# Hybrid decoder layer with three mixers and a routed mixture of experts

A Trainium2 kernel in raw Bass, and a series of changes to it. Each change is traced through the code, then its result is given.

One block gives SP, Pool, ACT, DVE and PE their own instruction streams, and counted semaphores such as `unit_ps`, `xn_dve` and `xg_act` order them. PE transposes and multiplies into the eight banks of `ps`, while ACT and DVE evacuate those banks into SBUF, following the shared `walk` list through the mixer phase. The mixer outputs are projected and added into `x1`, then a second norm, a router and a shared expert run for two token tiles. Routed experts are processed in pairs of 64 slots: PE gathers token chunks that ACT and DVE copy into `xg`, runs gate, up and down matmuls with ring-buffered weights, and scatters the result into the four `ACC` banks. Four pairs share one gathered `xg` buffer, and two such buffers alternate.

## The inputs

The reference program's inputs, by name, type and shape:

~~~text
x: float32 [1, 256, 1024]
mem: float32 [1, 256, 1024]
norm_mix_g: float32 [1, 1024]
norm_mem_g: float32 [1, 1024]
w_in: float32 [1, 1024, 2304]
conv_w: float32 [1, 4, 256]
conv_b: float32 [1, 256]
w_rgate: float32 [1, 4, 64, 64]
b_rgate: float32 [1, 256]
w_igate: float32 [1, 4, 64, 64]
b_igate: float32 [1, 256]
lru_lambda: float32 [1, 256]
w_mem_kv: float32 [1, 1024, 512]
q_norm_g: float32 [1, 64]
k_norm_g: float32 [1, 64]
g_out_sb: float32 [1, 512]
g_out_rg: float32 [1, 256]
g_out_ca: float32 [1, 256]
w_out: float32 [1, 1024, 1024]
norm_ffn_g: float32 [1, 1024]
w_router: float32 [1, 1024, 64]
router_bias: float32 [1, 64]
w_gate_e: float32 [1, 64, 1024, 256]
w_up_e: float32 [1, 64, 1024, 256]
w_down_e: float32 [1, 64, 256, 1024]
w_gate_sh: float32 [1, 1024, 256]
w_up_sh: float32 [1, 1024, 256]
w_down_sh: float32 [1, 256, 1024]
~~~

## The kernel

This version passes the check below. Parts that the changes do not touch are left out, as marked.

~~~python
import concourse.bass as bass
from concourse import mybir
from contextlib import ExitStack
def hybrid_decoder_layer(
    nc: bass.Bass,
    x, mem, norm_mix_g, norm_mem_g, w_in, conv_w, conv_b, w_rgate, b_rgate, w_igate, b_igate, lru_lambda,
    w_mem_kv, q_norm_g, k_norm_g, g_out_sb, g_out_rg, g_out_ca, w_out, norm_ffn_g, w_router, router_bias,
    w_gate_e, w_up_e, w_down_e, w_gate_sh, w_up_sh, w_down_sh, out,
):
    F32, F32R, BF16, I32 = mybir.dt.float32, mybir.dt.float32r, mybir.dt.bfloat16, mybir.dt.int32
    ALU = mybir.AluOpType
    ACT = mybir.ActivationFunctionType
    AX = mybir.AxisListType
    P = 128
    _, SEQ, D = x.shape
    NT = SEQ // P
    KD = D // P
    HD = 64
    SB, RG, CA = 512, 256, 256
    SB_HEADS, CA_HEADS = SB // HD, CA // HD
    NE, GROUPS, DE = w_router.shape[2], 8, w_gate_e.shape[3]
    EG = NE // GROUPS
    KH = DE // P
    SLOTS = 64
    PAIRS = NE // 2
    EPS = 1e-6
    HUGE = 3.0e38
    SCALE = HD ** -0.5
    RING = 4
    KB = 1024
# ... lines 31 to 36 left out
    def at(name, offset, shape, dt=F32):
        return nc.alloc_sbuf_tensor_at(name, shape, dt, offset=offset)
    class Space:
        def __init__(self, offset):
            self.offset = offset
# ... lines 42 to 80 left out
    NZ = 3 * P
# ... lines 82 to 119 left out
    S = [rt(f"S{b}", [P, SEQ], F32R) for b in range(2)]
# ... lines 121 to 147 left out
    MIX, MEM, GOUT, CW, CB, BR, BI, LAM, QN, KN = 0, 8, 16, 24, 32, 34, 36, 38, 40, 41
    with ExitStack() as ctx:
        ps = ctx.enter_context(nc.psum_tensor("ps", [P, 8, 512], F32))
        U, T, Y, ACC = 0, 1, (2, 3), (4, 5, 6, 7)
# ... lines 152 to 164 left out
        ) = [ctx.enter_context(nc.semaphore(name)) for name in """
# ... lines 166 to 177 left out
        wA_loaded = [ctx.enter_context(nc.semaphore(f"wA_loaded{g}")) for g in range(4)]
        wR_loaded = [ctx.enter_context(nc.semaphore(f"wR_loaded{g}")) for g in range(3)]
        gu_loaded = [ctx.enter_context(nc.semaphore(f"gu_loaded{i}")) for i in range(RING)]
        d_loaded = [ctx.enter_context(nc.semaphore(f"d_loaded{i}")) for i in range(RING)]
        block = ctx.enter_context(nc.Block())
        owner = ["act" if n % 2 == 0 else "dve" for n in range(18)]
        owner += ["dve", "dve", "act", "act"] + ["act"] * 4 + ["dve"] * 5 + [None, None] + ["dve"] * 2
        walk = [("unit", n) for n in range(8)] + [("memT", 0)]
        for i in range(1, 15):
            walk.append(("unit", 7 + i))
            if i <= 8:
                walk.append(("z", i - 1))
            if 3 <= i <= 10:
                walk.append(("t", i - 3))
# ... lines 192 to 196 left out
        SUMS = (26, 33, 34)
        projections = [(g, t, half) for gs, ts in (((0,), (0, 1)), ((1, 2), (0,)), ((1, 2), (1,)))
                       for g in gs for t in ts for half in range(2)]
        ACT_K, DVE_K = [0, 1, 4, 5], [2, 3, 6, 7]
        def freed(eng, n):
            count = owner[:n + 1].count(owner[n])
            eng.wait_ge(unit_act if owner[n] == "act" else unit_dve, count)
        def slot(j):
            return (j + 1) % RING
        def fills(it, j):
            return 4 * it + (j + 1) // RING + 1
# ... lines 208 to 213 left out
            def cols(c, n):
                return w_in[0][:, c:c + n].rearrange("(k p) n -> p k n", p=P)
            sp.dma_start(x_in[:], x[0].rearrange("(t p) d -> p t d", p=P)).then_inc(x_loaded, 16)
            def rows(v, n):
                return v.rearrange("(a p) -> a p", a=n)
# ... lines 219 to 270 left out
        def _(pool):
            chain = [0]
            def link(ins):
                chain[0] += 1
                ins.then_inc(pool_chain, 1)
                pool.wait_ge(pool_chain, chain[0])
            def diagonal(t, value_off, cmp, lo, n):
                return pool.affine_select(out=t, in_=t, compare_op=cmp, fill=value_off, base=lo, pattern=[[-1, n]],
                                          channel_multiplier=1)
# ... lines 280 to 315 left out
            link(pool.tensor_tensor(y_sq[:, 0:2, :], y_sq[:, 0:2, :], y_sq[:, 2:4, :], ALU.add))
            pool.tensor_tensor(y_sq[:, 0, :], y_sq[:, 0, :], y_sq[:, 1, :], ALU.add).then_inc(ysum_pool, 1)
            pool.wait_ge(unit_ps, 26)
            pool.dma_start(g_ffn[:], norm_ffn_g[0].partition_broadcast(P)).then_inc(gffn_loaded, 16)
            for k in (4, 6):
                pool.wait_ge(ysq_act, k + 2)
                pool.tensor_tensor(y_sq[:, k, :], y_sq[:, k, :], y_sq[:, k + 1, :], ALU.add).then_inc(ysum_pool, 1)
            pool.wait_ge(s_gu_ps, 2)
            link(pool.memset(yhi[:].bitcast(F32), 0.0))
            link(pool.memset(ylo[:].bitcast(F32), 0.0))
            pool.memset(S[1][:].bitcast(F32), 0.0).then_inc(zeroed, 1)
        @block.scalar
        def _(act):
            chain = [0]
            def link(ins):
                chain[0] += 1
                ins.then_inc(act_chain, 1)
                act.wait_ge(act_chain, chain[0])
            def squares(src, col, n0):
                for t in range(NT):
                    if n0 + t:
                        act.wait_ge(ssq_act, n0 + t)
                    nc.scalar.activation(ca_sq[:].rearrange("p a t c -> p (a t c)"), src[:, t, :], ACT.Square,
                                         accum_out=stat[:, col + t:col + t + 1]).then_inc(ssq_act, 1)
            def root(col, n):
                act.wait_ge(xn_dve, n)
                nc.scalar.activation(stat[:, col + 2:col + 4], stat[:, col + 2:col + 4], ACT.Sqrt).then_inc(std_act, 1)
            act.wait_ge(consts, 1)
            nc.scalar.activation(stat[:, 14:15], stat[:, 14:15], ACT.Sqrt).then_inc(act_chain, 1)
            chain[0] += 1
            act.wait_ge(x_loaded, 16)
            squares(x_in, 0, 0)
            root(0, 1)
            for w, t in ((w_rgate, wg_r), (w_igate, wg_i)):
                wv = w[0].rearrange("(j two) c d -> two c j d", two=2)
                for half in range(2):
                    act.dma_start(t[half * HD:(half + 1) * HD], wv[half]).then_inc(wg_loaded, 16)
            act.wait_ge(vec_dve, 1)
            for k in ACT_K:
                act.wait_ge(xT_ps, k // 2 + 1)
                nc.scalar.mul(hT[:, k, :], ps[:, 4 + k // 2, k % 2 * SEQ:(k % 2 + 1) * SEQ], vec[:, MIX + k:MIX + k + 1]).then_inc(xT_act, 1)
            act.wait_ge(mem_loaded, 16)
            squares(mem_in, 4, 2)
            root(4, 4)
            act.wait_ge(lam_dve, 1)
            nc.scalar.activation(lam[:, 1, :], lam[:, 0, :], ACT.Exp).then_inc(lam_act, 1)
            def evac(n):
                act.wait_ge(unit_ps, n + 1)
                b = ps[:, n % 4, :]
                if n < 8:
                    nc.scalar.copy(qk[:, n, :], b[:, 0:SEQ]).then_inc(unit_act, 1)
                elif n < 10:
                    nc.scalar.copy(v_sb[:, n - 8, :], b).then_inc(unit_act, 1)
                elif n < 12:
                    nc.scalar.copy(ca_raw[:, 0, n - 10, :], b[:, 0:CA]).then_inc(unit_act, 1)
                elif n < 14:
                    link(nc.scalar.copy(v_ca[:, n - 12, :], b[:, CA:2 * CA]))
                    nc.scalar.copy(ca_raw[:, 1, n - 12, :], b[:, 0:CA]).then_inc(unit_act, 1)
                elif n < 16:
                    nc.scalar.copy(xpad[:, n - 14, 3:3 + SEQ], b[:, 0:SEQ]).then_inc(unit_act, 1)
                elif n < 18:
                    nc.scalar.copy(gate[:, n - 16, :], b[:, 0:SEQ]).then_inc(unit_act, 1)
                else:
                    dst, bias = (rg_r, BR) if n == 20 else (rg_i, BI)
                    link(nc.scalar.activation(dst[:, 0, :], b[:, 0:SEQ], ACT.Sigmoid, bias=vec[:, bias:bias + 1]))
                    nc.scalar.activation(dst[:, 1, :], b[:, SEQ:2 * SEQ], ACT.Sigmoid,
                                         bias=vec[:, bias + 1:bias + 2]).then_inc(unit_act, 1)
            def evac_x2T(t):
                act.wait_ge(x2T_ps, 2 * t + 1)
                nc.scalar.copy(xn2T[:, 0:4, t * P:(t + 1) * P],
                               ps[:, 2 * t, :].rearrange("p (k q) -> p k q", k=4)).then_inc(x2T_act, 1)
            def square_and_gain(k):
                nc.scalar.activation(y_sq[:, k, :], yT[:, k, :], ACT.Square).then_inc(ysq_act, 1)
                nc.scalar.mul(yT[:, k, :], yT[:, k, :], vec[:, GOUT + k:GOUT + k + 1]).then_inc(yg_act, 1)
            for kind, n in walk:
                if kind == "unit" and owner[n] == "act":
                    evac(n)
                elif kind == "memT":
                    for k in ACT_K:
                        act.wait_ge(memT_ps, k // 2 + 1)
                        nc.scalar.mul(memT[:, k, :], ps[:, 4 + k // 2, k % 2 * SEQ:(k % 2 + 1) * SEQ],
                                      vec[:, MEM + k:MEM + k + 1]).then_inc(memT_act, 1)
                elif kind == "z":
                    act.wait_ge(z_ps, n + 1)
# ... lines 400 to 404 left out
                elif kind == "t":
                    act.wait_ge(wT_ps, n + 1)
                    nc.scalar.copy(wT[n % 2][:], ps[:, 6, 0:NZ]).then_inc(wT_act, 1)
                elif kind == "ca_norm":
                    act.wait_ge(ca_ss_dve, 1)
# ... lines 410 to 439 left out
            for g in range(3):
                if g:
                    for i in range(2):
                        act.wait_ge(yrg_dve if g == 1 else oca_dve, i + 1)
                        square_and_gain(2 + 2 * g + i)
                freed(act, SUMS[g])
                nc.scalar.activation(g_rs[:, g, :], g_rs[:, g, :], ACT.Sqrt).then_inc(g_rt_act, 1)
            for t in range(NT):
                act.wait_ge(x1_dve, 8 + 4 * t)
                act.wait_ge(ssq_act, 4 + t)
                nc.scalar.activation(ps[:, 4 + 2 * t:6 + 2 * t, :], x1[:, t, :].rearrange("p (a b) -> p a b", a=2),
                                     ACT.Square, accum_out=stat[:, t:t + 1]).then_inc(ssq_act, 1)
                act.wait_ge(xn_dve, 7 + 2 * t)
                nc.scalar.activation(stat[:, 2 + t:3 + t], stat[:, 2 + t:3 + t], ACT.Sqrt).then_inc(std_act, 1)
                evac_x2T(t)
            for t in range(NT):
                act.wait_ge(rt_ps, t + 1)
                nc.scalar.activation(score[:, t, :], ps[:, 4 + t, 0:NE], ACT.Sigmoid).then_inc(score_act, 1)
                act.wait_ge(s_gu_ps, t + 1)
                nc.scalar.activation(s_sg[:, t, :], ps[:, t, 0:DE], ACT.Silu).then_inc(s_sg_act, 1)
            for t in range(NT):
                nc.scalar.copy(xhi[:, t], xn2[:, t]).then_inc(split_act, 1)
            for i in range(KD // 2):
                act.wait_ge(gather_ps, 2 * i + 1)
                nc.scalar.copy(xg[0][:, 2 * i, :], ps[:, Y[0], :]).then_inc(xg_act, 1)
            def overflow(p):
                lo = nc.scalar.value_load(cum[0:1, bass.ds(2 * p, 1)], min_val=0, max_val=NE)
                hi = nc.scalar.value_load(cum[0:1, bass.ds(2 * p + 2, 1)], min_val=0, max_val=NE)
                with nc.scalar.If(hi > lo):
                    with nc.scalar.Fori(lo, hi) as j:
                        act.wait_ge(ov_gather_ps, 2 * j + 1)
                        nc.scalar.copy(ov_xg[:, 0:4, :], ps[:, Y[0], :].rearrange("p (a b) -> p a b", a=4)).then_inc(ov_xg_act, 1)
                        act.wait_ge(ov_pt_ps, j + 1)
                        nc.scalar.copy(ov_S[:], ps[:, T, 0:SEQ]).then_inc(ov_S_act, 1)
                        act.wait_ge(ov_gu_ps, 2 * j + 3)
                        act.wait_ge(h_dve, p + 1)
# ... lines 476 to 504 left out
        def _(dve):
            chain = [0]
            def link(ins):
                chain[0] += 1
                ins.then_inc(dve_chain, 1)
                dve.wait_ge(dve_chain, chain[0])
            def mean_eps(col, n_ssq):
                dve.wait_ge(ssq_act, n_ssq)
                nc.vector.tensor_scalar(stat[:, col + 2:col + 4], stat[:, col:col + 2], 1.0 / D, EPS, ALU.mult,
                                        ALU.add).then_inc(xn_dve, 1)
            def scale_rows(src, dst, col, n_std):
                dve.wait_ge(std_act, n_std)
                link(nc.vector.reciprocal(stat[:, col + 2:col + 4], stat[:, col + 2:col + 4]))
                for t in range(NT):
                    nc.vector.tensor_scalar(dst[:, t, :], src[:, t, :], stat[:, col + 2 + t:col + 3 + t], None,
                                            ALU.mult).then_inc(xn_dve, 1)
            mean_eps(0, 2)
            scale_rows(x_in, xn, 0, 1)
            dve.wait_ge(vec_ps, 1)
            nc.vector.tensor_copy(vec[:], ps[:, 3, 0:42]).then_inc(vec_dve, 1)
            dve.wait_ge(vec_dve, 1)
            for k in DVE_K:
                dve.wait_ge(xT_ps, k // 2 + 1)
                nc.vector.tensor_scalar(hT[:, k, :], ps[:, 4 + k // 2, k % 2 * SEQ:(k % 2 + 1) * SEQ], vec[:, MIX + k:MIX + k + 1], None,
                                        ALU.mult).then_inc(xT_dve, 1)
            mean_eps(4, 4)
            scale_rows(mem_in, memn, 4, 2)
            link(nc.vector.tensor_scalar(lam[:, 2, :], vec[:, LAM:LAM + 2], -1.0, None, ALU.mult))
            nc.vector.tensor_tensor(lam[:, 0, :], vec[:, LAM:LAM + 2], lam[:, 2, :], ALU.min).then_inc(lam_dve, 1)
            def log1p():
                dve.wait_ge(lam_act, 1)
                e = lam[:, 1, :]
                link(nc.vector.tensor_scalar(lam[:, 3, :], e, 2.0, None, ALU.add))
                link(nc.vector.reciprocal(lam[:, 3, :], lam[:, 3, :]))
                link(nc.vector.tensor_tensor(lam[:, 3, :], e, lam[:, 3, :], ALU.mult))
                link(nc.vector.tensor_tensor(lam[:, 4, :], lam[:, 3, :], lam[:, 3, :], ALU.mult))
                terms = 9
                link(nc.vector.tensor_scalar(lam[:, 5, :], lam[:, 4, :], 2.0 / (2 * terms + 1), 2.0 / (2 * terms - 1),
                                             ALU.mult, ALU.add))
                for n in range(terms - 2, -1, -1):
                    link(nc.vector.tensor_tensor(lam[:, 5, :], lam[:, 5, :], lam[:, 4, :], ALU.mult))
                    link(nc.vector.tensor_scalar(lam[:, 5, :], lam[:, 5, :], 2.0 / (2 * n + 1), None, ALU.add))
                link(nc.vector.tensor_tensor(lam[:, 5, :], lam[:, 5, :], lam[:, 3, :], ALU.mult))
                link(nc.vector.tensor_scalar(lam[:, 6, :], lam[:, 2, :], 0.0, None, ALU.max))
                link(nc.vector.tensor_tensor(lam[:, 6, :], lam[:, 6, :], lam[:, 5, :], ALU.add))
                nc.vector.tensor_scalar(lam[:, 7, :], lam[:, 6, :], -8.0, None, ALU.mult).then_inc(lam_dve, 1)
            def evac(n):
                dve.wait_ge(unit_ps, n + 1)
                b = ps[:, n % 4, :]
                if n < 8:
                    dst, src = qk[:, n, :], b[:, 0:SEQ]
                elif n < 10:
                    dst, src = v_sb[:, n - 8, :], b
                elif n < 12:
                    dst, src = ca_raw[:, 0, n - 10, :], b[:, 0:CA]
                elif n < 14:
                    link(nc.vector.tensor_copy(v_ca[:, n - 12, :], b[:, CA:2 * CA]))
                    dst, src = ca_raw[:, 1, n - 12, :], b[:, 0:CA]
                elif n < 16:
                    dst, src = xpad[:, n - 14, 3:3 + SEQ], b[:, 0:SEQ]
                elif n < 18:
                    dst, src = gate[:, n - 16, :], b[:, 0:SEQ]
                else:
                    j = n - 18
                    nc.vector.tensor_scalar(qkca[:, 2 * j:2 * j + 2, :], b.rearrange("p (c q) -> p c q", c=2),
                                            vec[:, QN + j:QN + j + 1], None, ALU.mult).then_inc(unit_dve, 1)
                    return
                nc.vector.tensor_copy(dst, src).then_inc(unit_dve, 1)
# ... lines 573 to 589 left out
                link(nc.vector.tensor_tensor(rg_g[:], gate[:], gate[:], ALU.mult))
                link(nc.vector.tensor_scalar(rg_g[:], rg_g[:], 0.044715, 1.0, ALU.mult, ALU.add))
                nc.vector.tensor_tensor(rg_g[:], rg_g[:], gate[:], ALU.mult).then_inc(gelu_dve, 1)
            for kind, n in walk:
                if kind == "unit" and owner[n] == "dve":
                    evac(n)
                elif kind == "memT":
                    for k in DVE_K:
                        dve.wait_ge(memT_ps, k // 2 + 1)
                        nc.vector.tensor_scalar(memT[:, k, :], ps[:, 4 + k // 2, k % 2 * SEQ:(k % 2 + 1) * SEQ],
                                                vec[:, MEM + k:MEM + k + 1], None, ALU.mult).then_inc(memT_dve, 1)
                elif kind == "z":
                    if n == 0:
                        dve.wait_ge(zeroed, 1)
                    dve.wait_ge(mask_pool, 4 * n + 4)
                    b = n % 2
                    kp, rs = keep[b], rest[b]
                    nc.vector.tensor_tensor_scan(rs[:, 0:P][:, ::-1], kp[:, 0:P][:, ::-1], zeros[:, 0:P], 1.0,
                                                 ALU.mult, ALU.add).then_inc(dve_chain, 1)
                    nc.vector.tensor_tensor_scan(rs[:, P + 1:NZ + 1][:, ::-1], kp[:, P:NZ][:, ::-1], zeros[:], 1.0,
                                                 ALU.mult, ALU.add).then_inc(dve_chain, 1)
                    chain[0] += 2
                    dve.wait_ge(dve_chain, chain[0])
# ... lines 613 to 665 left out
            def residual(u):
                g, t, half = projections[u]
                if t == 0 and half == 0:
                    dve.wait_ge(g_rt_act, g + 1)
                    link(nc.vector.reciprocal(g_rs[:, g, :], g_rs[:, g, :]))
                dve.wait_ge(wo_ps, u + 1)
                if g:
                    dve.wait_ge(x1_dve, projections.index((g - 1, t, half)) + 1)
                c = slice(half * 512, (half + 1) * 512)
                nc.vector.scalar_tensor_tensor(x1[:, t, c], ps[:, ACC[2 * t + half], :], g_rs[:, g, t:t + 1], x1[:, t, c],
                                               ALU.mult, ALU.add).then_inc(x1_dve, 1)
# ... lines 677 to 710 left out
            def second_norm(t):
                dve.wait_ge(ssq_act, 5 + t)
                rms = stat[:, 2 + t:3 + t]
                nc.vector.tensor_scalar(rms, stat[:, t:t + 1], 1.0 / D, EPS, ALU.mult, ALU.add).then_inc(xn_dve, 1)
                dve.wait_ge(std_act, 3 + t)
                link(nc.vector.reciprocal(rms, rms))
                dve.wait_ge(gffn_loaded, 16)
                nc.vector.scalar_tensor_tensor(xn2[:, t], x1[:, t, :].rearrange("q (p k) -> q k p", k=KD), rms,
                                               g_ffn[:].rearrange("q (p k) -> q k p", k=KD), ALU.mult,
                                               ALU.mult).then_inc(xn_dve, 1)
            def evac_x2T(t):
                dve.wait_ge(x2T_ps, 2 * t + 2)
                nc.vector.tensor_copy(xn2T[:, 4:8, t * P:(t + 1) * P],
                                      ps[:, 2 * t + 1, :].rearrange("p (k q) -> p k q", k=4)).then_inc(x2T_dve, 1)
            def route(t):
                dve.wait_ge(score_act, t + 1)
                link(nc.vector.tensor_tensor(choice[:, t, :], score[:, t, :], rbias[:], ALU.add))
                for g in range(GROUPS):
                    nc.vector.max(top8[:, t, g, :], choice[:, t, g * EG:(g + 1) * EG]).then_inc(dve_chain, 1)
                chain[0] += GROUPS
                dve.wait_ge(dve_chain, chain[0])
                link(nc.vector.tensor_tensor(grp[:, t, 0:GROUPS], top8[:, t, :, 0], top8[:, t, :, 1], ALU.add))
                link(nc.vector.memset(grp[:, t, 12:16], -HUGE))
                link(nc.vector.max(gtop[:, t, :], grp[:, t, :]))
                link(nc.vector.match_replace(grep[:, t, :], gtop[:, t, :], grp[:, t, :], -HUGE))
                link(nc.vector.tensor_tensor(grep[:, t, 0:GROUPS], grep[:, t, 0:GROUPS], grp[:, t, 0:GROUPS], ALU.is_equal))
                link(nc.vector.tensor_scalar(grp[:, t, 0:GROUPS], grep[:, t, 0:GROUPS], -1.0, 1.0, ALU.mult, ALU.add))
                link(nc.vector.tensor_scalar(grep[:, t, 0:GROUPS], grep[:, t, 0:GROUPS], -HUGE, None, ALU.mult))
                cg = cand[:, t, :].rearrange("p (g e) -> p g e", g=GROUPS)
                taken = grp[:, t, 0:GROUPS].unsqueeze(2).to_broadcast([P, GROUPS, EG])
                off = grep[:, t, 0:GROUPS].unsqueeze(2).to_broadcast([P, GROUPS, EG])
                link(nc.vector.tensor_tensor(cg, choice[:, t, :].rearrange("p (g e) -> p g e", g=GROUPS), taken, ALU.mult))
                link(nc.vector.tensor_tensor(cg, cg, off, ALU.add))
                link(nc.vector.max(gtop[:, t, :], cand[:, t, :]))
                link(nc.vector.match_replace(repl[:, t, :], gtop[:, t, :], cand[:, t, :], HUGE))
                link(nc.vector.tensor_scalar(repl[:, t, :], repl[:, t, :], HUGE, None, ALU.is_equal))
                nc.vector.tensor_copy(picked[:, t, :], repl[:, t, :]).then_inc(route_dve, 1)
            def shared_hidden(t):
                dve.wait_ge(s_sg_act, t + 1)
                nc.vector.tensor_tensor(s_h[:, t].rearrange("q k p -> q p k"), s_sg[:, t, :].rearrange("q (p k) -> q p k", k=KH),
                                        ps[:, t, DE:2 * DE].rearrange("q (p k) -> q p k", k=KH), ALU.mult).then_inc(s_h_dve, 1)
            second_norm(0)
            residual(8)
            residual(9)
            evac_x2T(0)
            residual(10)
            residual(11)
            second_norm(1)
            dve.wait_ge(rb_loaded, 16)
            dve.wait_ge(consts, 3)
            evac_x2T(1)
            for t in range(NT):
                route(t)
                shared_hidden(t)
            dve.wait_ge(count_ps, 1)
            link(nc.vector.scalar_tensor_tensor(posm[:], ps[:, 3, 0:NT * NE].rearrange("p (t e) -> p t e", t=NT), 1.0,
                                                repl[:], ALU.add, ALU.mult))
            dve.wait_ge(s_hT_ps, 1)
            nc.vector.tensor_copy(s_hT[:], ps[:, 2, :].rearrange("p (k t) -> p k t", k=KH)).then_inc(s_hT_dve, 1)
            def build_pick(o, buf):
                for t in range(NT):
# ... lines 772 to 780 left out
            link(nc.vector.tensor_tensor(cr[:, 1, 0:NE], cr[:, 1, 0:NE], cr[:, 2, 0:NE], ALU.add))
            link(nc.vector.tensor_tensor_scan(cr[:, 0, 1:NE + 1], cr[:, 1, 0:NE], cr[:, 3, 0:NE], 0.0, ALU.add, ALU.add))
            nc.vector.tensor_copy(cum[:], cr[:, 0, :]).then_inc(cum_dve, 1)
            for t in range(NT):
                dve.wait_ge(split_act, t + 1)
                nc.vector.tensor_tensor(xlo[:, t], xn2[:, t], xhi[:, t].bitcast(F32), ALU.subtract).then_inc(split_dve, 1)
            link(nc.vector.tensor_tensor(gatew[:], repl[:], score[:], ALU.mult))
            link(nc.vector.reduce_sum(stat[:, 4:6], gatew[:], AX.X))
            link(nc.vector.tensor_scalar(stat[:, 4:6], stat[:, 4:6], 1e-20, None, ALU.add))
            link(nc.vector.reciprocal(stat[:, 4:6], stat[:, 4:6]))
            for t in range(NT):
                link(nc.vector.tensor_scalar(gatew[:, t, :], gatew[:, t, :], stat[:, 4 + t:5 + t], 2.5, ALU.mult, ALU.mult))
            g4 = gatew[:].rearrange("p t (n two) -> p t n two", two=2)
            link(nc.vector.tensor_copy(gates2[:, :, :, 0:2], g4))
            nc.vector.tensor_tensor(gates2[:, :, :, 2:4], g4, gates2[:, :, :, 0:2].bitcast(F32),
                                    ALU.subtract).then_inc(gates_dve, 1)
            for i in range(KD // 2):
                dve.wait_ge(gather_ps, 2 * i + 2)
                nc.vector.tensor_copy(xg[0][:, 2 * i + 1, :], ps[:, Y[1], :]).then_inc(xg_dve, 1)
            dve.wait_ge(cum_dve, 1)
            def slot_gates(dst, sem, sides=(0, 1)):
                for part, side in enumerate(sides):
                    rws = slice(part * SLOTS, (part + 1) * SLOTS)
                    nc.vector.reduce_sum(dst[rws], ps[rws, T, SEQ + side:SEQ + side + 3:2], AX.X).then_inc(sem, 1)
            def hidden(dst, sem):
                nc.vector.tensor_tensor(dst[:].rearrange("q k p -> q p k"), e_sg[:].rearrange("q (p k) -> q p k", k=KH),
                                        ps[:, U, DE:2 * DE].rearrange("q (p k) -> q p k", k=KH), ALU.mult).then_inc(sem, 1)
            def hidden_T(sem):
                nc.vector.tensor_copy(e_hT[:], ps[:, U, 0:2 * P].rearrange("p (k t) -> p k t", k=KH)).then_inc(sem, 1)
            def overflow(p):
                c0 = nc.vector.value_load(cum[0:1, bass.ds(2 * p, 1)], min_val=0, max_val=NE)
# ... lines 812 to 818 left out
            def overflow_item(e, side, j, c):
                dve.wait_ge(ov_scatter_ps, j + 1)
                first = nc.s_assert_within(
                    c * P + SLOTS, SLOTS, SLOTS + P,
                    skip_runtime_bounds_check_because="an expert has at most 256 tokens, so at most two items")
                for t in range(NT):
                    nc.vector.tensor_tensor(ov_pick[:, t, :], iota1[:, bass.ds(first, P)],
                                            posm[:, t, bass.ds(e, 1)].to_broadcast([P, P]),
                                            ALU.is_equal).then_inc(ov_pick_dve, 1)
                dve.wait_ge(ov_gather_ps, 2 * j + 2)
                nc.vector.tensor_copy(ov_xg[:, 4:8, :], ps[:, Y[1], :].rearrange("p (a b) -> p a b", a=4)).then_inc(ov_xg_dve, 1)
                dve.wait_ge(ov_S_act, j + 1)
                slot_gates(ov_gslot[:], ov_gslot_dve, (side, side))
                dve.wait_ge(ov_sg_act, j + 1)
                hidden(ov_h, ov_h_dve)
                dve.wait_ge(ov_hT_ps, j + 1)
                hidden_T(ov_hTs_dve)
                dve.wait_ge(ov_gslot_dve, 2 * j + 2)
                for half in range(2):
                    dve.wait_ge(ov_yhi_act, 2 * j + half + 1)
                    c = slice(half * 512, (half + 1) * 512)
                    nc.vector.scalar_tensor_tensor(ylo[:, c], ps[:, Y[half], :], ov_gslot[:], yhi[:, c].bitcast(F32),
                                                   ALU.mult, ALU.subtract).then_inc(ov_ylo_dve, 1)
            def octets(it, gather_last):
                for j in range(8):
# ... lines 844 to 855 left out
                    hidden_T(hTs_dve)
                    dve.wait_ge(S_act, p + 2)
                    slot_gates(gslot[:, j % 2:j % 2 + 1], gslot_dve)
                    dve.wait_ge(gslot_dve, 2 * p + 2)
                    for half in range(2):
                        dve.wait_ge(yhi_act, 2 * p + half + 2)
                        c = slice(half * 512, (half + 1) * 512)
                        nc.vector.scalar_tensor_tensor(ylo[:, c], ps[:, Y[half], :], gslot[:, j % 2:j % 2 + 1],
                                                       yhi[:, c].bitcast(F32), ALU.mult, ALU.subtract).then_inc(ylo_dve, 1)
            dve.sem_inc(hTs_dve, 1)
            dve.sem_inc(ylo_dve, 1)
# ... lines 867 to 869 left out
            for t in range(NT):
                for half in range(2):
                    dve.wait_ge(last_ps, 2 * t + half + 1)
                    c = slice(half * 512, (half + 1) * 512)
                    nc.vector.tensor_tensor(x1[:, t, c], x1[:, t, c], ps[:, ACC[2 * t + half], :], ALU.add).then_inc(out_dve, 1)
        @block.tensor
        def _(pe):
            mm = nc.tensor.matmul
            pe.wait_ge(consts, 2)
            pe.wait_ge(vec_loaded, 16 * 14)
            nc.tensor.transpose(ps[:, 3, 0:42], vecs[:], ident[0:42, 0:42]).then_inc(vec_ps, 1)
            def transposes(src, b0, sem):
                for k in range(KD):
                    for t in range(NT):
                        c = (k % 2) * SEQ + t * P
                        last = nc.tensor.transpose(ps[:, b0 + k // 2, c:c + P], src(t, k), ident[:])
                    if k % 2:
                        last.then_inc(sem, 1)
            pe.wait_ge(xn_dve, 3)
            transposes(lambda t, k: xn[:, t, k * P:(k + 1) * P], 4, xT_ps)
            def unit(n):
                if n >= 4:
                    freed(pe, n - 4)
                b = ps[:, n % 4, :]
                if n < 8 or 14 <= n < 18:
                    if n < 8:
                        pe.wait_ge(wA_loaded[n // 2], 16)
                        w, c = wA[n // 2], n % 2 * P
                    else:
                        g, c = rg_cols[n]
                        pe.wait_ge(wR_loaded[g], 16)
                        w = wR[g]
                    for k in range(KD):
                        if n == 0:
                            if k in ACT_K:
                                pe.wait_ge(xT_act, ACT_K.index(k) + 1)
                            else:
                                pe.wait_ge(xT_dve, DVE_K.index(k) + 1)
                        last = mm(b[:, 0:SEQ], w[:, k, c:c + P], hT[:, k, :], start=k == 0, stop=k == KD - 1)
                elif n < 14:
# ... lines 910 to 1036 left out
            def transpose_xn2(t):
                pe.wait_ge(xn_dve, 8 + 2 * t)
                for k in range(KD):
                    last = nc.tensor.transpose(ps[:, 2 * t + k // 4, k % 4 * P:(k % 4 + 1) * P], xn2[:, t, k, :], ident[:])
                    if k % 4 == 3:
                        last.then_inc(x2T_ps, 1)
            def router(t):
                pe.wait_ge(x2T_act, t + 1)
                pe.wait_ge(x2T_dve, t + 1)
                for k in range(KD):
                    last = mm(ps[:, 4 + t, 0:NE], xn2T[:, k, t * P:(t + 1) * P], w_rt[:, k, :],
                              start=k == 0, stop=k == KD - 1)
                last.then_inc(rt_ps, 1)
            def shared_gate_up(t):
                for k in range(KD):
                    last = mm(ps[:, t, :], xn2T[:, k, t * P:(t + 1) * P], ring_gu[0][:, :, k, :],
                              start=k == 0, stop=k == KD - 1)
                last.then_inc(s_gu_ps, 1)
            def shared_transpose(t):
                pe.wait_ge(s_h_dve, t + 1)
                for kk in range(KH):
                    c = kk * SEQ + t * P
                    last = nc.tensor.transpose(ps[:, 2, c:c + P], s_h[:, t, kk, :], ident[:])
                return last
            transpose_xn2(0)
            router(0)
            transpose_xn2(1)
            pe.wait_ge(gu_loaded[0], 32)
            shared_gate_up(0)
            router(1)
            shared_gate_up(1)
            shared_transpose(0)
            pe.wait_ge(route_dve, 2)
            pb = ps[:, 3, :]
            mm(pb[:, 0:NE], upper[:], picked[:, 0, :], start=True, stop=True)
            mm(pb[:, NE:2 * NE], upper[:], picked[:, 1, :], start=True, stop=False)
            mm(pb[:, NE:2 * NE], ones_b[:], picked[:, 0, :], start=False, stop=True)
            mm(pb[:, 2 * NE:3 * NE], ones_b[:], picked[:, 0, :], start=True, stop=False)
            mm(pb[:, 2 * NE:3 * NE], ones_b[:], picked[:, 1, :], start=False, stop=True).then_inc(count_ps, 1)
            shared_transpose(1).then_inc(s_hT_ps, 1)
            pe.wait_ge(d_loaded[0], 16)
            pe.wait_ge(s_hT_dve, 1)
            pe.wait_ge(score_act, 2)
            for t in range(NT):
                for half in range(2):
                    for kk in range(KH):
# ... lines 1083 to 1086 left out
            def gather_chunk(k, buf, bank):
                for i, (part, t) in enumerate(((xhi, 0), (xhi, 1), (xlo, 0), (xlo, 1))):
                    last = mm(ps[:, bank, :], part[:, t, k, :], pick[buf][:, t, :], start=i == 0, stop=i == 3)
                last.then_inc(gather_ps, 1)
            pe.wait_ge(split_dve, 2)
            pe.wait_ge(pick_dve, 2)
            pe.wait_ge(cum_dve, 1)
            for k in range(KD):
                if k >= 2:
                    pe.wait_ge(xg_act if k % 2 == 0 else xg_dve, k // 2)
                gather_chunk(k, 0, Y[k % 2])
            def gate_up(rows_a, rows_b, na, nb, sem):
                for k in range(KD):
                    for side, (lhs, n) in enumerate(((rows_a, na), (rows_b, nb))):
                        last = mm(ps[side * SLOTS:(side + 1) * SLOTS, U, :], lhs(k), ring_gu[n][:, :, k, :],
                                  start=k == 0, stop=k == KD - 1)
                last.then_inc(sem, 2)
            def hidden_T(h, sem):
                for kk in range(KH):
                    last = nc.tensor.transpose(ps[:, U, kk * P:(kk + 1) * P], h[:, kk, :], ident[:])
                last.then_inc(sem, 1)
            def slots_T(picks, gate_cols, sem):
                for t in range(NT):
                    nc.tensor.transpose(ps[:, T, t * P:(t + 1) * P], picks(t).bitcast(F32), ident[:])
                for t in range(NT):
                    last = mm(ps[:, T, SEQ:SEQ + 4], picks(t), gate_cols(t), start=t == 0, stop=t == NT - 1)
                last.then_inc(sem, 1)
            def down(na, nb, sem):
                for half in range(2):
                    for kk in range(KH):
                        for side, n in enumerate((na, nb)):
                            last = mm(ps[side * SLOTS:(side + 1) * SLOTS, Y[half], :],
                                      e_hT[:, kk, side * SLOTS:(side + 1) * SLOTS],
                                      ring_d[n][:, kk, half * 512:(half + 1) * 512], start=kk == 0, stop=kk == KH - 1)
                    last.then_inc(sem, 1)
            def scatter(to_token, hi, lo, sem, final=False):
                for t in range(NT):
                    for half in range(2):
                        for i, y in enumerate((hi, lo)):
                            last = mm(ps[:, ACC[2 * t + half], :], to_token[:, t * P:(t + 1) * P],
                                      y[:, half * 512:(half + 1) * 512], start=False, stop=final and i == 1,
                                      skip_group_check=True)
                        if final:
                            last.then_inc(sem, 1)
                if not final:
                    last.then_inc(sem, 1)
            def overflow_item(p, j, n, d_fill):
                pe.wait_ge(ov_pick_dve, 2 * j + 2)
                pe.wait_ge(gates_dve, 1)
                for k in range(KD):
                    for t in range(NT):
                        last = mm(ps[:, Y[k // 4], k % 4 * P:(k % 4 + 1) * P], xn2[:, t, k, :],
                                  ov_pick[:, t, :].bitcast(F32), start=t == 0, stop=t == NT - 1)
                    if k % 4 == 3:
                        last.then_inc(ov_gather_ps, 1)
# ... lines 1142 to 1154 left out
                scatter(ov_S, yhi, ylo, ov_scatter_ps)
            def octets(it, gather_last):
                for j in range(8):
                    p, o, q, ob = 8 * it + j, 2 * it + j // 4, j % 4, j // 4
                    na, nb = slot(2 * j), slot(2 * j + 1)
                    more = ob == 0 or gather_last
                    if q == 0:
                        pe.wait_ge(xg_act, 4 * (o + 1))
                        pe.wait_ge(xg_dve, 4 * (o + 1))
                    pe.wait_ge(gu_loaded[na], 32 * fills(it, 2 * j))
                    pe.wait_ge(gu_loaded[nb], 32 * fills(it, 2 * j + 1))
                    pe.wait_ge(hTs_dve, p + 1)
                    c = 2 * q * SLOTS
                    gate_up(lambda k: xg[ob][:, k, c:c + SLOTS], lambda k: xg[ob][:, k, c + SLOTS:c + 2 * SLOTS],
                            na, nb, gu_ps)
                    pe.wait_ge(yhi_act, 2 * p + 1)
                    pe.wait_ge(ylo_dve, 2 * p + 1)
                    pe.wait_ge(S_act, p + 1)
                    if j == 0:
                        pe.wait_ge(zeroed, 2)
                    scatter(S[(j + 1) % 2], yhi, ylo, scatter_ps)
                    c0 = nc.tensor.value_load(cum[0:1, bass.ds(2 * p, 1)], min_val=0, max_val=NE)
                    c2 = nc.tensor.value_load(cum[0:1, bass.ds(2 * p + 2, 1)], min_val=0, max_val=NE)
                    with nc.tensor.If(c2 > c0):
                        c1 = nc.tensor.value_load(cum[0:1, bass.ds(2 * p + 1, 1)], min_val=0, max_val=NE)
                        for side, (lo, hi) in enumerate(((c0, c1), (c1, c2))):
                            with nc.tensor.If(hi > lo):
# ... lines 1182 to 1184 left out
                        if q == 0:
                            pe.wait_ge(pick_dve, 2 * (o + 2))
                        gather_chunk(2 * q, 1 - ob, Y[0])
                        gather_chunk(2 * q + 1, 1 - ob, Y[1])
                    pe.wait_ge(h_dve, p + 1)
                    hidden_T(e_h, hT_ps)
                    if j == 0:
                        pe.wait_ge(gates_dve, 1)
                    slots_T(lambda t: pick[ob][:, t, c:c + 2 * SLOTS], lambda t: gates2[:, t, bass.ds(p, 1), :], pt_ps)
                    pe.wait_ge(d_loaded[na], 16 * fills(it, 2 * j))
                    pe.wait_ge(d_loaded[nb], 16 * fills(it, 2 * j + 1))
                    pe.wait_ge(hTs_dve, p + 2)
                    if more:
                        pe.wait_ge(xg_act, 4 * (o + 1) + q + 1)
                        pe.wait_ge(xg_dve, 4 * (o + 1) + q + 1)
                    down(na, nb, y_ps)
            pe.sem_inc(pt_ps, 1)
# ... lines 1202 to 1205 left out
            octets(PAIRS // 8 - 1, False)
            pe.wait_ge(yhi_act, 2 * PAIRS + 1)
            pe.wait_ge(ylo_dve, 2 * PAIRS + 1)
            pe.wait_ge(S_act, PAIRS + 1)
            scatter(S[(PAIRS + 1) % 2], yhi, ylo, last_ps, final=True)
_INS = ['x', 'mem', 'norm_mix_g', 'norm_mem_g', 'w_in', 'conv_w', 'conv_b', 'w_rgate', 'b_rgate', 'w_igate', 'b_igate',
        'lru_lambda', 'w_mem_kv', 'q_norm_g', 'k_norm_g', 'g_out_sb', 'g_out_rg', 'g_out_ca', 'w_out', 'norm_ffn_g',
        'w_router', 'router_bias', 'w_gate_e', 'w_up_e', 'w_down_e', 'w_gate_sh', 'w_up_sh', 'w_down_sh']
def kernel(**inputs):
# ... lines 1215 to 1220 left out
    for name in _INS:
        a = _np.ascontiguousarray(inputs[name])
        arrays[f"in_{name}"] = a
        args.append(nc.dram_tensor(f"in_{name}", a.shape, _mybir.dt.from_np(a.dtype), kind="ExternalInput").ap())
    o = nc.dram_tensor("out_0", inputs["x"].shape, _mybir.dt.float32, kind="ExternalOutput").ap()
# ... lines 1226 to 1229 left out
~~~

## The check

Each version is built for the chip and then run in the instruction-level simulator with its race detector on. The run must end, and the outputs must be finite and agree with the reference within bounds. A version can fail by a data race (a PSUM bank conflict among them), a semaphore race, a deadlock, NaN or inf, wrong values, a read of memory that it has not written, or a refusal by the build. The simulator fills memory that was never written with NaN and refuses most reads of bytes that still belong to an earlier tile.

## Change 1, to the kernel above

~~~diff
--- before.py
+++ after.py
@@ -1073,7 +1073,12 @@
             mm(pb[:, NE:2 * NE], ones_b[:], picked[:, 0, :], start=False, stop=True)
             mm(pb[:, 2 * NE:3 * NE], ones_b[:], picked[:, 0, :], start=True, stop=False)
             mm(pb[:, 2 * NE:3 * NE], ones_b[:], picked[:, 1, :], start=False, stop=True).then_inc(count_ps, 1)
-            shared_transpose(1).then_inc(s_hT_ps, 1)
+            pe.wait_ge(s_h_dve, 2)
+            for t in range(NT):
+                for kk in range(KH):
+                    c = kk * SEQ + t * P
+                    last = nc.tensor.transpose(ps[:, 2, c:c + P], s_h[:, t, kk, :], ident[:])
+            last.then_inc(s_hT_ps, 1)
             pe.wait_ge(d_loaded[0], 16)
             pe.wait_ge(s_hT_dve, 1)
             pe.wait_ge(score_act, 2)
@@ -1132,7 +1137,6 @@
                     last.then_inc(sem, 1)
             def overflow_item(p, j, n, d_fill):
                 pe.wait_ge(ov_pick_dve, 2 * j + 2)
-                pe.wait_ge(gates_dve, 1)
                 for k in range(KD):
                     for t in range(NT):
                         last = mm(ps[:, Y[k // 4], k % 4 * P:(k % 4 + 1) * P], xn2[:, t, k, :],
@@ -1188,8 +1192,6 @@
                         gather_chunk(2 * q + 1, 1 - ob, Y[1])
                     pe.wait_ge(h_dve, p + 1)
                     hidden_T(e_h, hT_ps)
-                    if j == 0:
-                        pe.wait_ge(gates_dve, 1)
                     slots_T(lambda t: pick[ob][:, t, c:c + 2 * SLOTS], lambda t: gates2[:, t, bass.ds(p, 1), :], pt_ps)
                     pe.wait_ge(d_loaded[na], 16 * fills(it, 2 * j))
                     pe.wait_ge(d_loaded[nb], 16 * fills(it, 2 * j + 1))
~~~

The change writes out the last shared-expert transposes as a loop over both token tiles and removes the two PE waits on `gates_dve`. Two things are to be checked: whether `ps[:, 2, :]` holds complete transposes of both `s_h` tiles when `s_hT_ps` is raised, and whether `gates2` is ordered before every `slots_T` read by the waits that remain.

`ps[:, t, :]` is split at DE into two halves of a 512-column bank, so DE is 256 and KH is 2. `c = kk * SEQ + t * P` therefore takes 0, 256, 128 and 384, and the four 128-column transposes fill bank 2. `pe.wait_ge(s_h_dve, 2)` stands ahead of them, and `shared_hidden` raises `s_h_dve` once per tile. Tile 0 is transposed again from the same `s_h`, over the same columns. `s_hT_ps` hangs on the fourth transpose, and the Trainium skill's TensorE page has matmuls finish in program order, so bank 2 is complete.

On DVE the second write of `gates2` precedes the four `xg[0][:, 2 * i + 1, :]` copies, which take `xg_dve` to 4. PE passes `pe.wait_ge(xg_dve, 4 * (o + 1))`, which is 4, before the first pair's `slots_T` or overflow item. Every later `slots_T` is behind that wait in PE's stream, so `gates2` is ordered.

Verdict: it passes the check.

Result: the version passed the check.

## Change 2, to the kernel above

~~~diff
--- before.py
+++ after.py
@@ -354,9 +354,6 @@
             for k in ACT_K:
                 act.wait_ge(xT_ps, k // 2 + 1)
                 nc.scalar.mul(hT[:, k, :], ps[:, 4 + k // 2, k % 2 * SEQ:(k % 2 + 1) * SEQ], vec[:, MIX + k:MIX + k + 1]).then_inc(xT_act, 1)
-            act.wait_ge(mem_loaded, 16)
-            squares(mem_in, 4, 2)
-            root(4, 4)
             act.wait_ge(lam_dve, 1)
             nc.scalar.activation(lam[:, 1, :], lam[:, 0, :], ACT.Exp).then_inc(lam_act, 1)
             def evac(n):
@@ -390,6 +387,10 @@
             for kind, n in walk:
                 if kind == "unit" and owner[n] == "act":
                     evac(n)
+                elif kind == "mem_norm":
+                    act.wait_ge(mem_loaded, 16)
+                    squares(mem_in, 4, 2)
+                    root(4, 4)
                 elif kind == "memT":
                     for k in ACT_K:
                         act.wait_ge(memT_ps, k // 2 + 1)
@@ -1047,11 +1048,12 @@
                     last = mm(ps[:, 4 + t, 0:NE], xn2T[:, k, t * P:(t + 1) * P], w_rt[:, k, :],
                               start=k == 0, stop=k == KD - 1)
                 last.then_inc(rt_ps, 1)
-            def shared_gate_up(t):
-                for k in range(KD):
+            def shared_gate_up(t, chunks=range(KD)):
+                for k in chunks:
                     last = mm(ps[:, t, :], xn2T[:, k, t * P:(t + 1) * P], ring_gu[0][:, :, k, :],
                               start=k == 0, stop=k == KD - 1)
-                last.then_inc(s_gu_ps, 1)
+                if k == KD - 1:
+                    last.then_inc(s_gu_ps, 1)
             def shared_transpose(t):
                 pe.wait_ge(s_h_dve, t + 1)
                 for kk in range(KH):
~~~

The change moves ACT's memory-norm squares and root into a `mem_norm` branch of its `walk` loop, and lets `shared_gate_up` run over part of its chunks. Two things are to be checked: whether `shared_gate_up` raises `s_gu_ps` exactly once per token tile, and whether ACT reaches `squares(mem_in, 4, 2)` in time for DVE's `mean_eps(4, 4)` wait on `ssq_act`.

`shared_gate_up` now raises `s_gu_ps` under `if k == KD - 1:`. The calls `shared_gate_up(0)` and `shared_gate_up(1)` both take the default `range(KD)`, whose last k is 7, so each raises the semaphore once. The total is 2, which `pool.wait_ge(s_gu_ps, 2)` asks for, and this place holds.

ACT's `squares(x_in, 0, 0)` takes `ssq_act` to 2. The next two increments belong to `squares(mem_in, 4, 2)`, now inside `for kind, n in walk:`. Ahead of that loop ACT executes `act.wait_ge(lam_dve, 1)`. DVE first raises `lam_dve` on the ALU.min into `lam[:, 0, :]`, and that line follows `mean_eps(4, 4)`, which begins by waiting for `ssq_act` 4.

The circle closes. DVE stands at `ssq_act` 2 of 4, so `lam_dve` stays 0. ACT stands at `lam_dve` 0 of 1, so it enters no branch of `walk`, wherever a `mem_norm` entry might be, and `ssq_act` stays 2. The second norm's increments lie still further behind on ACT. Neither engine can move again.

Verdict: it deadlocks.

Result: the version deadlocked.

~~~text
DeadlockException: Deadlock detected!
simulate(): machine quiescent with 34 timeline(s) still parked — deadlock:
  core 0 I-10443: parked on DeviceAcquire { device: Engine { engine: Activation, component: WAIT_STAGE }, role: OTHER, parts: DeviceParts { mask: 65535, mode: 0 } }
  core 0 I-1818: parked on SemWait { wait: SyncWait { sync_type: semaphore, id: 113, ant_name: Some("ssq_act"), wait_mode: sem_ge_imm, wait_value: Some(4), wait_reg: None }, receive_overhead_ns: 7 }
  core 0 I-1820: parked on DeviceAcquire { device: Engine { engine: DVE, component: WAIT_STAGE }, role: OTHER, parts: DeviceParts { mask: 65535, mode: 0 } }
  core 0 I-1822: parked on DeviceAcquire { device: Engine { engine: DVE, component: WAIT_STAGE }, role: OTHER, parts: DeviceParts { mask: 65535, mode: 0 } }
[cut]
~~~

## Change 3, to the kernel above

~~~diff
--- before.py
+++ after.py
@@ -335,7 +335,7 @@
                 for t in range(NT):
                     if n0 + t:
                         act.wait_ge(ssq_act, n0 + t)
-                    nc.scalar.activation(ca_sq[:].rearrange("p a t c -> p (a t c)"), src[:, t, :], ACT.Square,
+                    nc.scalar.activation(ps[:, 6:8, :], src[:, t, :].rearrange("p (a b) -> p a b", a=2), ACT.Square,
                                          accum_out=stat[:, col + t:col + t + 1]).then_inc(ssq_act, 1)
             def root(col, n):
                 act.wait_ge(xn_dve, n)
@@ -353,7 +353,7 @@
             act.wait_ge(vec_dve, 1)
             for k in ACT_K:
                 act.wait_ge(xT_ps, k // 2 + 1)
-                nc.scalar.mul(hT[:, k, :], ps[:, 4 + k // 2, k % 2 * SEQ:(k % 2 + 1) * SEQ], vec[:, MIX + k:MIX + k + 1]).then_inc(xT_act, 1)
+                nc.scalar.mul(hT[:, k, :], ps[:, k // 2, k % 2 * SEQ:(k % 2 + 1) * SEQ], vec[:, MIX + k:MIX + k + 1]).then_inc(xT_act, 1)
             act.wait_ge(mem_loaded, 16)
             squares(mem_in, 4, 2)
             root(4, 4)
@@ -521,11 +521,11 @@
             mean_eps(0, 2)
             scale_rows(x_in, xn, 0, 1)
             dve.wait_ge(vec_ps, 1)
-            nc.vector.tensor_copy(vec[:], ps[:, 3, 0:42]).then_inc(vec_dve, 1)
+            nc.vector.tensor_copy(vec[:], ps[:, 5, 0:42]).then_inc(vec_dve, 1)
             dve.wait_ge(vec_dve, 1)
             for k in DVE_K:
                 dve.wait_ge(xT_ps, k // 2 + 1)
-                nc.vector.tensor_scalar(hT[:, k, :], ps[:, 4 + k // 2, k % 2 * SEQ:(k % 2 + 1) * SEQ], vec[:, MIX + k:MIX + k + 1], None,
+                nc.vector.tensor_scalar(hT[:, k, :], ps[:, k // 2, k % 2 * SEQ:(k % 2 + 1) * SEQ], vec[:, MIX + k:MIX + k + 1], None,
                                         ALU.mult).then_inc(xT_dve, 1)
             mean_eps(4, 4)
             scale_rows(mem_in, memn, 4, 2)
@@ -877,7 +877,7 @@
             mm = nc.tensor.matmul
             pe.wait_ge(consts, 2)
             pe.wait_ge(vec_loaded, 16 * 14)
-            nc.tensor.transpose(ps[:, 3, 0:42], vecs[:], ident[0:42, 0:42]).then_inc(vec_ps, 1)
+            nc.tensor.transpose(ps[:, 5, 0:42], vecs[:], ident[0:42, 0:42]).then_inc(vec_ps, 1)
             def transposes(src, b0, sem):
                 for k in range(KD):
                     for t in range(NT):
@@ -886,10 +886,13 @@
                     if k % 2:
                         last.then_inc(sem, 1)
             pe.wait_ge(xn_dve, 3)
-            transposes(lambda t, k: xn[:, t, k * P:(k + 1) * P], 4, xT_ps)
+            transposes(lambda t, k: xn[:, t, k * P:(k + 1) * P], 0, xT_ps)
             def unit(n):
                 if n >= 4:
                     freed(pe, n - 4)
+                elif n == 1:
+                    pe.wait_ge(xT_act, KD // 2)
+                    pe.wait_ge(xT_dve, KD // 2)
                 b = ps[:, n % 4, :]
                 if n < 8 or 14 <= n < 18:
                     if n < 8:
~~~

The change moves the `x` transposes to banks 0 to 3, the `vecs` transpose to bank 5 and the squares' output to banks 6 and 7. Two things are to be checked: whether `unit(0)` to `unit(3)` write a bank only after its `hT` reads allow it, and whether `ps[:, 6:8, :]` is free of other accesses whenever `squares` writes it.

The `x` transposes now fill bank `k // 2`, so chunks 0 and 1 share bank 0, and ACT scales both, since `ACT_K` starts 0, 1. Each read raises `xT_act` by one. `unit(0)` writes into `ps[:, 0, :]`, and before its k = 0 matmul it waits for `xT_act` at `ACT_K.index(0) + 1`, which is 1. That covers ACT's read of chunk 0 alone. The read of chunk 1, columns 256:512 of bank 0, is the second `xT_act` increment and may still be running while PE writes columns 0:256. The new waits for `KD // 2` sit under `elif n == 1`, so they come after `unit(0)` has written bank 0.

The columns are disjoint, yet the Trainium skill's PSUM page forbids two engines on one bank and quadrant at once, reads included, so the overlap is an error on the chip too.

`squares` writes banks 6 and 7, both times ahead of ACT's `walk` loop. The `memT` reads of banks 4 to 7 come inside that loop, and `memn` itself depends on `ssq_act` through `mean_eps(4, 4)`. That place holds; bank 0 has an unordered PE write against an ACT read.

Verdict: it fails with a data race.

Result: the version failed with a data race.

~~~text
PsumBankConflict: PSUM bank conflict (core 0): PE WRITE(ps) and the earlier Activation READ(ps) both use PSUM bank 0, partitions 0-31, and nothing orders them: the earlier instruction is Activation instruction #10 and engine PE is only synchronized with Activation instructions through #9. Two engines may not access one 2048-byte PSUM bank within the same 32-partition quadrant at the same time, reads included and whether or not their bytes overlap (here partitions 0-127 on Activation and 0-127 on PE): the bank is one single-ported RAM per partition and the hardware does not arbitrate. On trn2 the NEFF runs to completion and NRT reports TRAINIUM_NC_ERROR_TYPE_PSUM_COLLISION (NRT_EXEC_COMPLETED_WITH_ERR, code 1004), a colliding read can return corrupted data and a colliding Activation or DVE write is mostly dropped; measured for every pairing of a PE write, an Activation read or write and a DVE read or write in one block, clean across quadrants and across banks. Order the two with a semaphore wait, or put them on different banks. (neuron-cc's scheduler fences such pairs, in a pass concourse does not run; Tile serializes the accesses to each PSUM bank.)
[cut]
~~~
